# A change to a kernel

A Trainium2 kernel in raw Bass. Each change is traced through the code before it is run; then its result is given, and at the end why.

## The inputs

From the reference program:

~~~python
D_MODEL = 1024
BATCH = 1
SEQ = 256
DEPTH = 1
HEAD_DIM = 64
N_BRANCH = 4
BRANCH_WIDTH = D_MODEL // 2
SWA_HEADS = BRANCH_WIDTH // HEAD_DIM
SWA_KV_HEADS = SWA_HEADS // 4
SWA_WINDOW = 128
SWA_BLOCK = 128
CONV_CH = BRANCH_WIDTH
CONV_WIDTH = 31
FOX_HEADS = BRANCH_WIDTH // HEAD_DIM
FOX_QBLOCK = 128
FOX_FGATE_BIAS = 3.0
MOBA_HEADS = BRANCH_WIDTH // HEAD_DIM
MOBA_BLOCK = 256
MOBA_TOPK = 3
MOBA_QCHUNK = 128
D_FF = 2816
FFN_CONV_WIDTH = 3
REL_BUCKETS = 32
REL_MAX_DIST = 128
N_BIAS_HEADS = SWA_HEADS + MOBA_HEADS
EPS = 1e-6
NEG = -1e30
IN_SIZES = (
    SWA_HEADS * HEAD_DIM, SWA_KV_HEADS * HEAD_DIM, SWA_KV_HEADS * HEAD_DIM,
    2 * CONV_CH,
    FOX_HEADS * HEAD_DIM, FOX_HEADS * HEAD_DIM, FOX_HEADS * HEAD_DIM, FOX_HEADS,
    MOBA_HEADS * HEAD_DIM, MOBA_HEADS * HEAD_DIM, MOBA_HEADS * HEAD_DIM,
    N_BRANCH * D_MODEL,
)
D_IN = sum(IN_SIZES)
IN_SPLITS = tuple(int(s) for s in np.cumsum(IN_SIZES)[:-1])
CHUNK = 64
Q_BLOCK = 128
X_HEADS = 4
def setup_inputs(seed=0):
    out = dict(first_inputs(seed))
    for name, value in second_inputs(seed + 1).items():
        if name != "x":
            out[name + "_2"] = value
    return out
def setup_inputs(seed=0):
    import zlib
    import numpy as np
    out = dict(_drawn_inputs(seed))
    spreads = {}
    factors = {'sinks': 3.907,
     'lambda_k2_2': 3.256,
     'xattn_norm_g_2': 5.12,
     'mem_norm_g_2': 5.295,
     'b_gu_2': 47.185,
     'b_down_2': 54.216,
     'final_norm_g_2': 7.928,
     'ffn_norm_g_2': 6.332,
     'b_router_2': 8.0}
    for name, (base, spread) in spreads.items():
        noise = np.random.default_rng([zlib.crc32(name.encode()), seed]).standard_normal(out[name].shape)
        drawn = base * np.exp(spread * noise) if base else spread * noise
        out[name] = __import__('jax').numpy.asarray(drawn.astype(out[name].dtype))
    for name, factor in factors.items():
        out[name] = (out[name] * factor).astype(out[name].dtype)
    return out
~~~

## The kernel

This version passes the check below. Parts that the changes do not touch are left out, as marked.

~~~python
import math
from contextlib import ExitStack
import concourse.bass as bass
import numpy as np
from concourse import mybir
F32 = mybir.dt.float32
F32R = mybir.dt.float32r
I32 = mybir.dt.int32
ALU = mybir.AluOpType
ACT = mybir.ActivationFunctionType
AX = mybir.AxisListType
P = 128
S = 256
TT = S // P
D = 1024
KT = D // P
BR = D // 2
BT = BR // P
HD = 64
SWA_H, KV_H = 8, 2
# ... lines 21 to 31 left out
ROT, THETA = 16, 500000.0
LAM_INIT = 0.8 - 0.6 * math.exp(-0.3 * 0)
X_H, X_HD = 4, 256
POOL_W = (2, 4, 8, 16)
# ... lines 36 to 41 stand in the diff
OFF, _at = {}, 0
for _n, _s in SIZES.items():
# ... lines 44 to 47 left out
HIGHS = 2
AREAS = 29480
SMALL = 1848
def shape_constants():
    i = np.arange(P)
    parts = {}
# ... lines 54 to 65 left out
    base = (np.float32(THETA) ** (-np.arange(0, ROT, 2, dtype=np.float32) / np.float32(ROT))).astype(np.float32)
    for p in range(P):
        if p % HD < ROT:
            freq[p, 0] = base[(p % HD) % half]
# ... lines 70 to 75 stand in the diff
    inv = np.zeros((P, 4 * 16))
    for g, w in enumerate(POOL_W):
        inv[:, g * 16:(g + 1) * 16] = 1.0 / np.minimum(np.arange(16) + 1, w)
# ... lines 79 to 91 left out
        parts[name] = e
    where, at = {}, 0
# ... lines 94 to 96 left out
    return np.concatenate([np.asarray(a, np.float32) for a in parts.values()], axis=1), where
# ... lines 98 to 110 left out
        self.handle, self.by, self.count, self.at = handle, by, 0, {}
    def step(self, *name):
        self.count += self.by
        if name:
            self.at[name] = self.count
        return self.handle, self.by
    def mark(self, *name):
        self.at[name] = self.count
    def last(self):
        return self, self.count
# ... lines 121 to 125 left out
    def wait_ge(self, done, value):
        if self.passed.get(done, 0) < value:
            self.passed[done] = value
            self.engine.wait_ge(done.handle, value)
class Banks:
    def __init__(self):
        self.of = {}
        self.fresh()
    def fresh(self):
        self.idle, self.until = list(range(8)), [[] for _ in range(8)]
    def take(self, q, name):
        b = self.idle.pop(0)
        for done, step in self.until[b]:
            q.wait_ge(*done[step])
        self.of[name] = b
    def give(self, name, *until):
        b = self.of[name]
        self.until[b] = until
        self.idle.append(b)
class Split:
    def __init__(self, hi, lo):
        self.hi, self.lo = hi, lo
    def __getitem__(self, where):
        return Split(self.hi[where], self.lo[where])
def tiles(ap, n):
    return ap.rearrange("p (n s) -> p n s", n=n)
def hybrid_moe_program(nc, a, out, const_cols):
    ctx = ExitStack()
    with ctx:
# ... lines 155 to 157 left out
        over_pe, over_act, over_dve = (Done(sem(n)) for n in ("over_pe_done", "over_act_done", "over_dve_done"))
        def load_sem(name):
# ... lines 160 to 167 stand in the diff
        def at(name, col, n, parts=P, dt=F32):
            return nc.alloc_sbuf_tensor_at(name, [parts, n], dt, offset=BASE + 4 * col)[:, :]
        def rounded(name, col, n):
            return at(name + "_r", col, n, dt=F32R)
        n_const = sum(w for _, w in const_cols.values())
        CONST, COLS = 0, -(-n_const // 8) * 8
        X = COLS + 4 * P
        H = X + KT * S
# ... lines 176 to 192 left out
        diag_dram = nc.dram_tensor("diag_dram", (BIAS_H, TOEP), F32).ap()
        banks = Banks()
        def bank(name):
            return bank_t[banks.of.get(name, 0)]
        sm_at = [SML]
        def small(name, n, parts=P, dt=F32):
# ... lines 199 to 202 left out
        def C(name, p0=0, p1=P):
            c, w = const_cols[name]
            return const_sb[p0:p1, c:c + w]
        ident, ones = C("ident"), C("ones")
        rows = [
            [("ln1_g", a["ln1_g"][0], 8), ("b_gate", a["b_gate"][0], 32), ("conv_b", a["conv_b"][0], 4),
             ("conv_ln_g", a["conv_ln_g"][0], 4), ("conv_ln_b", a["conv_ln_b"][0], 4), ("ln2_g", a["ln2_g"][0], 8),
             ("ffn_b", a["ffn_conv_b"][0], 44), ("final_g", a["final_g"], 8)],
            [("tap0", a["ffn_conv_w"][0, 0], 44), ("tap1", a["ffn_conv_w"][0, 1], 44),
             ("attn_g", a["attn_norm_g_2"][0], 8), ("xattn_g", a["xattn_norm_g_2"][0], 8),
# ... lines 213 to 246 left out
        GATE = YT + 16 * S
        gate = tiles(at("gate", GATE, 32 * S), 32)
        QKV = GATE + 32 * S
        free = [QKV]
        def area(name, n, parts=P):
            c = free[0]
            free[0] += n
            assert free[0] <= AR + AREAS, (name, free[0] - AR - AREAS)
            return at(name, c, n, parts)
# ... lines 256 to 279 left out
        free[0] = QKV
# ... lines 281 to 292 left out
        free[0] = QKV
# ... lines 294 to 298 left out
        free[0] = GATE
        up, uq, uk = (tiles(area(n, BT * S), BT) for n in ("up", "uq", "uk"))
# ... lines 301 to 307 left out
        two = [at(f"two{i}", AR + 2 * S + i * (16 + S), 16 + S) for i in range(2)]
        rot_tmp = [at(f"rot_tmp{i}", AR + (5 + i) * S, S) for i in range(4)]
        cq, co = memt, mix
# ... lines 311 to 333 stand in the diff
        iota2 = C("iota2")
        y_sb = at("y_sb", H, TT * D).rearrange("p (t d) -> p t d", t=TT)
        w_in, w_in2, w_ckv, w_up, w_down = a["w_in"][0], a["w_in_2"][0], a["w_ckv_2"][0], a["w_up"][0], a["w_down"][0]
        w_gu, w_dn = a["w_gu_2"][0], a["w_down_2"][0]
# ... lines 338 to 413 left out
        def full_of(name):
            return slot_f[slot_of.get(name, "ring0")]
        def parts_of(name):
            return Split(high_r[split_at[name] % HIGHS], slot_r[slot_of.get(name, "ring0")])
        def landed(name):
            return slot_in[slot_of.get(name, "ring0")][("unit", name)]
# ... lines 420 to 435 left out
        MEM_STEPS = ((0, 1), (2, 3), (4, 5), (6, 7), ())
# ... lines 437 to 442 stand in the diff
            return dscore[head] if m == 0 else dscore[DIFF_H + head % 2]
        def engines_of(n):
            return (pe, act, dve) if n < NE else (over_pe, over_act, over_dve)
        def sq_by(norm, i):
            return act if i % 2 or norm in ("mem_g", "final_g", "attn_g") else dve
        def tensor_program(e):
            q = Waits(e)
            def matmul(o, lhs, rhs, start, stop):
                return e.matmul(o, lhs, rhs, start=start, stop=stop, skip_group_check=True)
# ... lines 452 to 455 left out
            def turn(name, src, ready, by):
                for i in range(4):
# ... lines 458 to 460 left out
                    for j in range(2):
                        for t in range(TT):
                            last = e.transpose(b[:, j * S + t * P:j * S + (t + 1) * P],
# ... lines 464 to 681 left out
                w = Split(*(tiles(t, 2) for t in (parts_of(("down", i)).hi, parts_of(("down", i)).lo)))
# ... lines 683 to 808 left out
            q.wait_ge(*wrt_in["wrt"])
            for t in range(TT):
                for k in range(KT):
                    q.wait_ge(*dve["h", "ffn_g", k])
# ... lines 813 to 828 stand in the diff
            matmul(b[:, 0:NE], C("tri"), mask[:, 0, :], True, True)
            matmul(b[:, NE:2 * NE], C("tri"), mask[:, 1, :], True, False)
            matmul(b[:, NE:2 * NE], ones, mask[:, 0, :], False, True)
# ... lines 832 to 920 stand in the diff
                o = Waits(e, q.passed)
                o.wait_ge(*over_dve["table"])
                e.transpose(b_pick[0:NE, 0:P], tbl[:, 0:NE], ident)
                e.transpose(b_pick[0:NE, P:2 * P], tbl[:, NE:2 * NE], ident)
                e.transpose(b_pick[0:NE, 2 * P:3 * P], T_START, ident)
                e.transpose(b_pick[0:NE, 3 * P:4 * P], T_END, ident).then_inc(*over_pe.step("table"))
                o.wait_ge(*over_dve["owner"])
                for t in range(TT):
# ... lines 929 to 941 stand in the diff
            e.dma_start(const_sb[:, 0:4 * P], a["consts"][:, 0:4 * P]).then_inc(*first_in.step("first"))
# ... lines 943 to 952 left out
            def load(q, name, transfers, used_by):
                slot, until = idle.pop(0)
                if until == "block2" or until == "moe":
                    after_all(q, until)
                elif until:
                    q.wait_ge(*until[0][until[1]])
                slot_of[name] = slot
                for view, src in transfers:
                    e.dma_start(view(slot_f[slot]), src).then_inc(*slot_in[slot].step("unit", name))
                idle.append((slot, (used_by, name if isinstance(name, tuple) else (name,))))
            for name, transfers in units.items():
# ... lines 964 to 969 left out
                load(q, name, transfers, pe)
            for slot in ("high0", "high1"):
# ... lines 972 to 994 stand in the diff
                e.dma_start(outv[:, t, :], y_sb[:, t, :]).then_inc(*out_stored.step("out", t))
            q.wait_ge(*out_stored["out", 1])
        def gpsimd_program(e):
# ... lines 998 to 1067 left out
            for g, win in enumerate(POOL_W):
# ... lines 1069 to 1083 left out
                q.wait_ge(*pool.last())
                e.tensor_tensor(o, o, u, ALU.subtract).then_inc(*pool.step("pooled", g))
            pool.mark("xattn start")
            pool.mark("cross start")
# ... lines 1088 to 1096 stand in the diff
            def af(o, i, f, **k):
                return e.activation(o, i, f, **k)
# ... lines 1099 to 1110 left out
            def evac(name, dst, src, step, scale=None):
                q.wait_ge(*pe[step])
                if scale is None:
                    af(dst, src, ACT.Copy).then_inc(*act.step(*name))
                else:
                    af(dst, src, ACT.Copy, scale=scale).then_inc(*act.step(*name))
# ... lines 1117 to 1357 left out
            for two_heads in ((0, 1), (2, 3)):
# ... lines 1359 to 1372 left out
                for head in two_heads:
                    q.wait_ge(*dve["cheads", head])
                    af(mix_s.hi[:, 2 * head:2 * head + 2, :], co[:, 2 * head:2 * head + 2, :], ACT.Copy).then_inc(
                        *act.step("co hi", head))
            act.mark("ffn start")
            add_residual("co", "ffn_g")
# ... lines 1379 to 1423 stand in the diff
                    *act.step("out squares", t))
            for t in range(TT):
                q.wait_ge(*act["out squares", t])
                af(scal[:, 8 + t:9 + t], scal[:, 8 + t:9 + t], ACT.Sqrt, bias=eps_col[EPS2]).then_inc(*act.step("out root", t))
        def vector_program(e):
            q = Waits(e)
            split_done = [0]
            def tt(o, i, j, op):
                return e.tensor_tensor(o, i, j, op)
            def ts(o, i, s1, op1, s2=None, op2=None):
                if op2 is None:
                    return e.tensor_scalar(o, i, s1, None, op1)
                return e.tensor_scalar(o, i, s1, s2, op1, op2)
            def stt(o, i, s, j, op1, op2):
                return e.scalar_tensor_tensor(out=o, in0=i, scalar=s, in1=j, op0=op1, op1=op2)
            def own():
                q.wait_ge(*dve.last())
            def ahead(name, more=1):
                for u in split_order[split_done[0]:split_at[name] + more + 1]:
                    split_done[0] += 1
                    hi, full, lo = high_r[split_at[u] % HIGHS], full_of(u), parts_of(u).lo
# ... lines 1445 to 1450 left out
            def evac(name, dst, src, step):
                q.wait_ge(*pe[step])
                e.tensor_copy(dst, src).then_inc(*dve.step(*name))
# ... lines 1454 to 1489 left out
                e.tensor_copy(diag_sb[i], bank(f"diag{i}")[0:(SWA_H, MOBA_H)[i], 0:TOEP]).then_inc(*dve.step("diag", i))
# ... lines 1491 to 1815 left out
            def spread(c):
                return c.broadcast_to([P, TT, NE])
            per_token = scal[:, 0:3 * TT].rearrange("p (n t o) -> p n t o", n=3, o=1)
            left, total = per_token[:, 0, :, :], per_token[:, 2, :, :]
# ... lines 1820 to 1835 left out
            for t in range(TT):
                e.tensor_tensor_scan(tmp2[:, t, :], ones[:, 0:NE], tmp[:, t, :], 0.0, ALU.mult, ALU.add).then_inc(*dve.step())
            own()
            tt(tmp2, tmp2, spread(left), ALU.is_le).then_inc(*dve.step())
            own()
# ... lines 1841 to 1874 stand in the diff
                if n:
                    q.wait_ge(*engines_of(n - 1)[1]["tanh", n - 1])
                    q.wait_ge(*engines_of(n - 1)[0]["hT", n - 1])
                ts(ga, b_gate[:, :], LIMIT, ALU.min).then_inc(*mine.step("gate in", n))
                ts(upv, b_up[:, :], LIMIT, ALU.min, -LIMIT, ALU.max).then_inc(*mine.step("up in", n))
                q.wait_ge(*mine.last())
                stt(upv, upv, 1.0, ga, ALU.add, ALU.mult).then_inc(*mine.step())
# ... lines 1882 to 1895 stand in the diff
                def mine():
                    o.wait_ge(*over_dve.last())
# ... lines 1898 to 1918 left out
                e.tensor_copy(T_TURNED, b[0:NE, :]).then_inc(*over_dve.step())
                mine()
                ts(T_OWNER, iota2[0:NE, 0:OVER], T_TURNED[:, 384:385], ALU.is_lt).then_inc(*over_dve.step())
# ... lines 1922 to 1940 stand in the diff
                for c in range(2):
                    cs = slice(c * 512, (c + 1) * 512)
                    q.wait_ge(*act["x_tok", t, c])
                    tt(x_tok[:, t, cs], bank(("y", 2 * t + c))[:, :], x_tok[:, t, cs], ALU.add).then_inc(*dve.step("sum", t))
            q.wait_ge(*fg_in["fg"])
            for t in range(TT):
# ... lines 1947 to 1950 left out
                stt(y_sb[:, t, :], x_tok[:, t, :], r, fg_row, ALU.mult, ALU.mult).then_inc(*dve.step("out", t))
        for p, blank in ((tensor_program, pe), (sync_program, None), (gpsimd_program, pool), (scalar_program, act),
# ... lines 1953 to 1959 stand in the diff
        block = ctx.enter_context(nc.Block())
        @block.sync
        def _(e):
            sync_program(e)
        @block.gpsimd
        def _(e):
            gpsimd_program(e)
        @block.scalar
        def _(e):
            scalar_program(e)
        @block.tensor
        def _(e):
            tensor_program(e)
        @block.vector
        def _(e):
# ... lines 1975 to 1995 left out
~~~

## The check

Each version is built for the chip and then run in the instruction-level simulator with its race detector on. The run must end, and the outputs must be finite and agree with the reference within bounds. A version can fail by a data race, a semaphore race, a deadlock, NaN or inf, wrong values, a read of memory that it has not written, or a refusal by the build. The simulator fills memory that was never written with NaN and refuses most reads of bytes that still belong to an earlier tile.

## Change 1, to the kernel above

~~~diff
--- before.py
+++ after.py
@@ -36,6 +36,7 @@
 NE, TOPK = 32, 4
 ALPHA, LIMIT = 1.702, 7.0
 CAP = 64
+BATCH = 4
 OVER = S * TOPK // (CAP + 1)
 TOEP = 384
 SIZES = dict(qa=512, ka=128, va=128, ub=1024, qc=512, kc=512, vc=512, fc=8, qd=512, kd=512, vd=512, gz=4 * D)
@@ -70,6 +71,8 @@
     parts["freq"] = freq
     parts["iota2"] = np.tile(np.arange(CAP), (P, 2))
     parts["part"] = i[:, None]
+    parts["slot"] = i[:, None] % CAP
+    parts["owners"] = np.concatenate([(i[:, None] // 64 == c) & (i[:, None] % NE == np.arange(NE)) for c in range(2)], axis=1)
     q, k = P + i[:, None], np.arange(S)[None, :]
     parts["causal"] = np.where(k <= q, 0.0, NEG)
     parts["chunk1"] = np.where(k // CHUNK <= q // CHUNK, 0.0, NEG)
@@ -160,8 +163,8 @@
             return Done(sem(name + "_landed"), 16)
         first_in, x_in, rest_in, rows_in, relb_in, bfg_in, sinks_in, wfc_in, lams_in, wrt_in, brt_in, pos_in = (
             load_sem(n) for n in ("first", "x", "rest", "rows", "relb", "bfg", "sinks", "wfc", "lams", "wrt", "brt", "pos"))
-        diag_out, fox_in, mem_in, bgu_in, bdn_in, fg_in, out_stored = (
-            load_sem(n) for n in ("diag", "fox", "mem", "bgu", "bdn", "fg", "out"))
+        diag_out, fox_in, mem_in, bias_landed, bdn_in, fg_in, out_stored = (
+            load_sem(n) for n in ("diag", "fox", "mem", "bias", "bdn", "fg", "out"))
         rows_ins = [rows_in] + [load_sem(f"rows{i}") for i in (1, 2, 3)]
         toep_in = [load_sem(f"toep{i}") for i in range(8)]
         BASE = -(-nc.sbuf_base // 64) * 64
@@ -311,23 +314,45 @@
         es = [at(f"es{i}", GATE + i * 512, 512) for i in range(2)]
         ps = [at(f"ps{i}", GATE + (2 + i) * 512, 512) for i in range(2)]
         free[0] = AR
-        h_tok, x_tok = (area(n, TT * D).rearrange("p (t d) -> p t d", t=TT) for n in ("h_tok", "x_tok"))
+        x_tok = area("x_tok", TT * D).rearrange("p (t d) -> p t d", t=TT)
+        HTOK = free[0]
+        ht_hi, ht_lo = (tiles(rounded(n, HTOK + i * TT * D, TT * D), TT) for i, n in enumerate(("h_tok_hi", "h_tok_lo")))
+        free[0] += 2 * TT * D
         def expert_table(name, n=NE):
             return area(name, TT * n).rearrange("p (t n) -> p t n", t=TT)
-        logit, mask, tmp, tmp2, gates_x, pos_x, shift_x = (
-            expert_table(n) for n in ("logit", "mask", "tie", "tie2", "gates_x", "pos_x", "shift_x"))
+        logit, mask, tmp, tmp2, gates_x, shift_x = (
+            expert_table(n) for n in ("logit", "mask", "tie", "tie2", "gates_x", "shift_x"))
         top8 = expert_table("top8", 8)
+        POS_ROWS = free[0]
+        pos_rows, gate_rows = expert_table("pos_rows", 2 * NE), expert_table("gate_rows", 2 * NE)
+        gate_rows_r = rounded("gate_rows", POS_ROWS + TT * 2 * NE, TT * 2 * NE).rearrange("p (t n) -> p t n", t=TT)
+        pos_x = pos_rows[:, :, 0:NE]
         cnt, scal = area("cnt", NE), area("scal", 16)
         gates_e = area("gates_e", S)[0:NE, :]
-        bgu, bdn = area("bgu", 2 * D)[0:NE, :], area("bdn", D)[0:NE, :]
+        bdn = area("bdn", D)[0:NE, :]
         fg_row = area("fg_row", D)
-        xg = [area(f"xg{i}", 512) for i in range(2)]
-        sel = [area(f"sel{i}", 256).rearrange("p (t n) -> p t n", t=TT) for i in range(2)]
-        selg = [area(f"selg{i}", 256).rearrange("p (t n) -> p t n", t=TT) for i in range(2)]
-        seT = [area(f"seT{i}", 256) for i in range(2)]
+        def rounded_area(name, n):
+            free[0] += n
+            return rounded(name, free[0] - n, n)
+        rows_e = rounded_area("rows_e", 2 * S)[0:2 * NE, :]
+        owners = rounded_area("owners", 2 * NE).rearrange("p (c n) -> p c n", c=2)
+        BIAS = free[0]
+        bias_r = rounded_area("bias", D)
+        bias_f = at("bias_sums", BIAS, D)
+        bias_of = [rounded_area(f"bias_of{i}", 2 * CAP) for i in range(2)]
+        SEL = free[0]
+        sel = rounded_area("sel", TT * BATCH * CAP).rearrange("p (t n) -> p t n", t=TT)
+        sel_f = at("sel_f", SEL, TT * P).rearrange("p (t n) -> p t n", t=TT)
+        seT = [rounded_area(f"seT{i}", S) for i in range(2)]
+        xg = [tiles(at(f"xg{i}", c, KT * BATCH * CAP), KT) for i, c in enumerate((H, X))]
+        GA = free[0]
         ga, upv, th_e = (area(n, 512) for n in ("ga", "upv", "th_e"))
+        bias_in = at("bias_in", GA, D)
         hbT = area("hbT", 512)
-        yb = [area(f"yb{i}", 512) for i in range(2)]
+        YB = free[0]
+        y_hi, y_lo = rounded_area("y_hi", 512), rounded_area("y_lo", 512)
+        y_hi_f = at("y_hi_f", YB, 512)
+        gate_s, gate_junk = area("gate_s", 8), area("gate_junk", S)
         tbl = area("tbl", 880)
         LAST_SLOT = AR + AREAS - 6 * SLOT
         assert free[0] <= LAST_SLOT
@@ -437,6 +462,8 @@
         NORM_START = {"ln2_g": "ln2 start", "xattn_g": "xattn start", "ffn_g": "ffn start"}
         T_START, T_END = tbl[:, 192:224], tbl[:, 160:192]
         T_TURNED, T_OWNER = tbl[0:NE, 256:768], tbl[0:NE, 768:768 + OVER]
+        T_PLACES = tbl[:, 800:800 + 4 * OVER].rearrange("p (t n) -> p t n", n=OVER)
+        T_OWNERS = tbl[:, 864:864 + OVER]
         def stat_of(kind, n):
             return stats[2 * KINDS.index(kind) + n % 2]
         def dmap(head, m):
@@ -813,16 +840,16 @@
                     m = matmul(bank("router")[:, t * NE:(t + 1) * NE], h[:, k, t * P:(t + 1) * P], wrt[:, k, :], k == 0, k == KT - 1)
             m.then_inc(*pe.step("router"))
             banks.give("router", (dve, "logits"))
-            def turn_back(name, src):
+            def turn_back(name, src, until):
                 for t in range(TT):
                     for c in range(2):
                         banks.take(q, (name, t, c))
                         for j in range(4):
                             m = e.transpose(bank((name, t, c))[:, j * P:(j + 1) * P], src[:, 4 * c + j, t * P:(t + 1) * P], ident)
                         m.then_inc(*pe.step(name, t, c))
-                        banks.give((name, t, c), (act, (name, t, c)))
-            turn_back("h_tok", h)
-            turn_back("x_tok", x)
+                        banks.give((name, t, c), *until(t, c))
+            turn_back("h_tok", h, lambda t, c: ((act, ("h_tok hi", t, c)), (dve, ("h_tok lo", t, c))))
+            turn_back("x_tok", x, lambda t, c: ((act, ("x_tok", t, c)),))
             banks.take(q, "counts")
             b = bank("counts")
             q.wait_ge(*dve["mask"])
@@ -832,89 +859,114 @@
             matmul(b[:, 2 * NE:3 * NE], ones, mask[:, 0, :], True, False)
             matmul(b[:, 2 * NE:3 * NE], ones, mask[:, 1, :], False, True).then_inc(*pe.step("counts"))
             banks.give("counts", (dve, "counts"))
-            banks.take(q, "gates")
-            q.wait_ge(*dve["gates"])
-            for t in range(TT):
-                m = e.transpose(bank("gates")[0:NE, t * P:(t + 1) * P], gates_x[:, t, :], ident)
-            m.then_inc(*pe.step("gates"))
-            banks.give("gates", (dve, "gates_e"))
             for name in (*(("y", i) for i in range(4)), "b gate", "b up", "b down", "b pick"):
                 banks.take(q, name)
             y_acc = [bank(("y", i)) for i in range(4)]
             b_gate, b_up, b_down, b_pick = (bank("b " + n) for n in ("gate", "up", "down", "pick"))
             sides = [(slice(0, CAP), 0), (slice(CAP, 2 * CAP), 512)]
-            def pick(q, n):
-                mine, acts, dves = engines_of(n)
-                q.wait_ge(*dves["sel", n])
-                q.wait_ge(*act["h_tok", 1, 1])
+            def pick(batch, r, into):
+                q.wait_ge(*dve["sel", batch])
+                for j in range(2):
+                    k = 2 * r + j
+                    for i, part in enumerate((ht_hi, ht_lo)):
+                        for t in range(TT):
+                            q.wait_ge(*((act, dve)[i][("h_tok hi", "h_tok lo")[i], t, k // 4]))
+                            m = matmul(into[:, j * S:(j + 1) * S], part[:, t, k * P:(k + 1) * P], sel[:, t, :],
+                                       i == 0 and t == 0, i == 1 and t == TT - 1)
+                m.then_inc(*pe.step("pick", batch, r))
+            def rows_of(n):
+                q.wait_ge(*act["expert rows"])
+                q.wait_ge(*act["owners"])
+                if 1 <= n <= NE - BATCH:
+                    q.wait_ge(*act["xg", (n - 1) // BATCH + 1, (n - 1) % BATCH])
                 if n:
-                    q.wait_ge(*engines_of(n - 1)[1]["seT", n - 1])
-                for k in range(KT):
-                    for t in range(TT):
-                        m = matmul(b_pick[:, k * CAP:(k + 1) * CAP], h_tok[:, t, k * P:(k + 1) * P], sel[n % 2][:, t, 0:CAP],
-                                   t == 0, t == TT - 1)
-                m.then_inc(*mine.step("pick", n))
-                q.wait_ge(*acts["xg", n])
-                for t in range(TT):
-                    m = e.transpose(b_pick[:, t * P:(t + 1) * P], selg[n % 2][:, t, :], ident)
-                m.then_inc(*mine.step("selT", n))
-            def gate_up(q, n, onehot):
-                mine, acts, dves = engines_of(n)
+                    q.wait_ge(*dve["slot gate", n - 1])
+                matmul(b_pick[:, :], owners[0:2 * NE, 0, n:n + 1].broadcast_to([2 * NE, P]), rows_e, True, True).then_inc(
+                    *pe.step("rows", n))
+            def bias(n):
                 if n:
-                    q.wait_ge(*engines_of(n - 1)[2]["up in", n - 1])
-                q.wait_ge(*bgu_in["bgu"])
+                    q.wait_ge(*dve["up in", n - 1])
+                q.wait_ge(*pool["bias of", n])
+                for i, bk in enumerate((b_gate, b_up)):
+                    matmul(bk[:, :], bias_of[n % 2], bias_r[:, i * 512:(i + 1) * 512], True, False)
+            def gate_up(q, n, k, lhs):
+                g = full_of(("gu", n, k))
+                q.wait_ge(*landed(("gu", n, k)))
                 for bk, base in ((b_gate, 0), (b_up, D)):
                     for rows_, c in sides:
-                        matmul(bk[rows_, :], onehot.broadcast_to([NE, CAP]), bgu[:, c + base:c + base + 512], True, False)
-                q.wait_ge(*acts["xg", n])
-                for k in range(KT):
-                    g = full_of(("gu", n, k))
-                    q.wait_ge(*landed(("gu", n, k)))
-                    for bk, base in ((b_gate, 0), (b_up, D)):
-                        for rows_, c in sides:
-                            m = matmul(bk[rows_, :], xg[n % 2][:, k * CAP:(k + 1) * CAP], g[:, c + base:c + base + 512], False,
-                                       k == KT - 1)
-                    m.then_inc(*mine.step("gu", n, k))
-            def down(q, n):
+                        m = matmul(bk[rows_, :], lhs, g[:, c + base:c + base + 512], False, k == KT - 1)
+                m.then_inc(*engines_of(n)[0].step("gu", n, k))
+            def turn_hidden(q, n):
                 mine, acts, dves = engines_of(n)
                 q.wait_ge(*dves["expert glu", n])
                 if n:
-                    q.wait_ge(*engines_of(n - 1)[1]["y", n - 1])
+                    before = engines_of(n - 1)
+                    q.wait_ge(*before[1]["y hi", n - 1])
+                    q.wait_ge(*before[2]["y lo", n - 1])
                 for j in range(4):
                     m = e.transpose(b_down[:, j * P:(j + 1) * P], upv[:, j * P:(j + 1) * P], ident)
                 m.then_inc(*mine.step("hT", n))
+            def down(q, n, u):
+                mine, acts, dves = engines_of(n)
                 q.wait_ge(*acts["hbT", n])
-                for u in range(KT // 2):
-                    wv = tiles(full_of(("dn", n, u)), 2)
-                    q.wait_ge(*landed(("dn", n, u)))
-                    for kk in range(2):
-                        f = 2 * u + kk
-                        lhs = hbT[:, f % 4 * P + f // 4 * CAP:f % 4 * P + (f // 4 + 1) * CAP]
-                        for rows_, c in sides:
-                            m = matmul(b_down[rows_, :], lhs, wv[:, kk, c:c + 512], f == 0, f == KT - 1)
-                    m.then_inc(*mine.step("dn", n, u))
-            def scatter(q, n, last=False):
+                wv = tiles(full_of(("dn", n, u)), 2)
+                q.wait_ge(*landed(("dn", n, u)))
+                for kk in range(2):
+                    f = 2 * u + kk
+                    lhs = hbT[:, f % 4 * P + f // 4 * CAP:f % 4 * P + (f // 4 + 1) * CAP]
+                    for rows_, c in sides:
+                        m = matmul(b_down[rows_, :], lhs, wv[:, kk, c:c + 512], f == 0, f == KT - 1)
+                m.then_inc(*mine.step("dn", n, u))
+            def scatter(q, n):
                 mine, acts, dves = engines_of(n)
-                q.wait_ge(*acts["y", n])
-                for t in range(TT):
-                    for c in range(2):
-                        m = matmul(y_acc[2 * t + c][:, :], seT[n % 2][c * CAP:(c + 1) * CAP, t * P:(t + 1) * P],
-                                   yb[n % 2][c * CAP:(c + 1) * CAP, :], False, last)
+                q.wait_ge(*dves["seT", n])
+                q.wait_ge(*acts["y hi", n])
+                q.wait_ge(*dves["y lo", n])
+                for part in (y_hi, y_lo):
+                    for t in range(TT):
+                        for c in range(2):
+                            rs = slice(c * CAP, (c + 1) * CAP)
+                            m = matmul(y_acc[2 * t + c][:, :], seT[n % 2][rs, t * P:(t + 1) * P], part[rs, :], False, False)
                 m.then_inc(*mine.step("scatter", n))
-            pick(q, 0)
-            for n in range(NE):
-                gate_up(q, n, ident[0:NE, n:n + 1])
-                if n:
-                    scatter(q, n - 1)
-                else:
+            for r in range(BATCH):
+                pick(0, r, y_acc[r])
+            for n in range(NE + 1):
+                if n < NE:
+                    bias(n)
+                    for k in (0, 1):
+                        q.wait_ge(*act["xg", n // BATCH, k // 2])
+                        gate_up(q, n, k, xg[n // BATCH % 2][:, k, n % BATCH * CAP:(n % BATCH + 1) * CAP])
+                if n == 0:
+                    q.wait_ge(*dve["gate rows"])
+                    for t in range(TT):
+                        m = e.transpose(b_down[0:NE, t * P:(t + 1) * P], gates_x[:, t, :], ident)
+                    m.then_inc(*pe.step("gates"))
+                    for i, src in enumerate((pos_rows, gate_rows)):
+                        for t in range(TT):
+                            m = e.transpose(b_pick[0:2 * NE, i * S + t * P:i * S + (t + 1) * P], src[:, t, :], ident)
+                    m.then_inc(*pe.step("expert rows"))
                     q.wait_ge(*bdn_in["bdn"])
                     q.wait_ge(*dve["gates_e"])
+                    for r in range(BATCH):
+                        q.wait_ge(*act["xg", 0, r])
                     for t in range(TT):
                         for c in range(2):
                             matmul(y_acc[2 * t + c][:, :], gates_e[:, t * P:(t + 1) * P], bdn[:, c * 512:(c + 1) * 512], True, False)
-                if n + 1 < NE:
-                    pick(q, n + 1)
-                down(q, n)
+                if n >= 2:
+                    scatter(q, n - 2)
+                if n < NE:
+                    rows_of(n)
+                if n:
+                    turn_hidden(q, n - 1)
+                for k in range(2, KT):
+                    if n < NE:
+                        q.wait_ge(*act["xg", n // BATCH, k // 2])
+                        gate_up(q, n, k, xg[n // BATCH % 2][:, k, n % BATCH * CAP:(n % BATCH + 1) * CAP])
+                    if n and k >= 4:
+                        down(q, n - 1, k - 4)
+                if n < NE - BATCH:
+                    q.wait_ge(*dve["slot gate", n])
+                    pick(n // BATCH + 1, n % BATCH, b_pick)
             scatter(q, NE - 1)
             q.wait_ge(*dve["flag"])
             with e.If(e.value_load(flag_sb[0:1, 0:1], min_val=0, max_val=S) > 0):
@@ -929,13 +981,36 @@
                     matmul(b_pick[:, t * OVER:(t + 1) * OVER], T_TURNED[:, t * P:(t + 1) * P], T_OWNER, True, True)
                 for t in range(TT):
                     matmul(b_pick[:, (2 + t) * OVER:(3 + t) * OVER], gates_e[:, t * P:(t + 1) * P], T_OWNER, True, True)
+                for j in range(4):
+                    matmul(b_pick[j * NE:(j + 1) * NE, 5 * OVER:6 * OVER], ident[0:NE, 0:NE], T_OWNER, True, True)
                 matmul(b_pick[0:1, 4 * OVER:5 * OVER], C("part", 0, NE), T_OWNER, True, True).then_inc(*over_pe.step("owners"))
+                o.wait_ge(*over_dve["table used"])
                 for i in range(OVER):
                     n = NE + i
-                    o.wait_ge(*over_dve["table used"])
-                    pick(o, n)
-                    gate_up(o, n, T_OWNER[:, i:i + 1])
-                    down(o, n)
+                    o.wait_ge(*over_dve["sel", n])
+                    for k in range(KT):
+                        for p, part in enumerate((ht_hi, ht_lo)):
+                            for t in range(TT):
+                                m = matmul(b_pick[:, k * CAP:(k + 1) * CAP], part[:, t, k * P:(k + 1) * P], sel[:, t, 0:CAP],
+                                           p == 0 and t == 0, p == 1 and t == TT - 1)
+                    m.then_inc(*over_pe.step("pick", n))
+                    o.wait_ge(*over_act["xg", n])
+                    for t in range(TT):
+                        e.transpose(b_pick[:, t * P:(t + 1) * P], sel_f[:, t, :], ident)
+                    for t in range(TT):
+                        m = matmul(b_pick[:, S:S + 1], sel_f[:, t, :], T_PLACES[:, 2 + t, i:i + 1], t == 0, t == TT - 1)
+                    m.then_inc(*over_pe.step("selT", n))
+                    if i:
+                        o.wait_ge(*over_dve["up in", n - 1])
+                    for j, bk in enumerate((b_gate, b_up)):
+                        for c, (rows_, _) in enumerate(sides):
+                            matmul(bk[rows_, :], T_OWNERS[rows_, i:i + 1].broadcast_to([CAP, CAP]), bias_f[rows_, j * 512:(j + 1) * 512],
+                                   True, False)
+                    for k in range(KT):
+                        gate_up(o, n, k, xg[0][:, k, 0:CAP])
+                    turn_hidden(o, n)
+                    for u in range(KT // 2):
+                        down(o, n, u)
                     scatter(o, n)
         def sync_program(e):
             q = Waits(e)
@@ -972,23 +1047,28 @@
                 idle.append((slot, "moe"))
             for slot in ("h_hi", "memt", "last"):
                 idle.append((slot, "moe"))
-            def expert_weights(q, n, gu, dn):
+            def load_gu(q, n, k, src):
+                load(q, ("gu", n, k), [(lambda s: s, src)], engines_of(n)[0])
+            def load_dn(q, n, u, src):
+                load(q, ("dn", n, u), [(lambda s: tiles(s, 2), src)], engines_of(n)[0])
+            for n in range(NE + 1):
                 for k in range(KT):
-                    load(q, ("gu", n, k), [(lambda s: s, gu(k))], engines_of(n)[0])
-                for u in range(KT // 2):
-                    load(q, ("dn", n, u), [(lambda s: tiles(s, 2), dn(u))], engines_of(n)[0])
-            for n in range(NE):
-                expert_weights(q, n, lambda k: w_gu[n, k * P:(k + 1) * P, :],
-                               lambda u: w_dn[n, u * 256:(u + 1) * 256, :].rearrange("(k p) n -> p k n", p=P))
+                    if n < NE:
+                        load_gu(q, n, k, w_gu[n, k * P:(k + 1) * P, :])
+                    if n and k >= 4:
+                        u = k - 4
+                        load_dn(q, n - 1, u, w_dn[n - 1, u * 256:(u + 1) * 256, :].rearrange("(k p) n -> p k n", p=P))
             q.wait_ge(*dve["flag"])
             with e.If(e.value_load(flag_sb[0:1, 0:1], min_val=0, max_val=S) > 0):
                 o = Waits(e, q.passed)
                 o.wait_ge(*over_dve["owners"])
                 for i in range(OVER):
                     own = e.value_load(flag_sb[0:1, 1 + i:2 + i], min_val=0, max_val=NE - 1)
-                    expert_weights(o, NE + i, lambda k: w_gu[bass.ds(own, 1), k * P:(k + 1) * P, :].rearrange("o p n -> (o p) n"),
-                                   lambda u: w_dn[bass.ds(own, 1), u * 256:(u + 1) * 256, :]
-                                   .rearrange("o (k p) n -> p (o k) n", p=P))
+                    for k in range(KT):
+                        load_gu(o, NE + i, k, w_gu[bass.ds(own, 1), k * P:(k + 1) * P, :].rearrange("o p n -> (o p) n"))
+                    for u in range(KT // 2):
+                        load_dn(o, NE + i, u, w_dn[bass.ds(own, 1), u * 256:(u + 1) * 256, :]
+                                .rearrange("o (k p) n -> p (o k) n", p=P))
             outv = out[0].rearrange("(t p) d -> p t d", p=P)
             for t in range(TT):
                 q.wait_ge(*dve["out", t])
@@ -1088,9 +1168,27 @@
             pool.mark("ffn start")
             pool.mark("moe")
             after_all(q, "moe")
-            e.dma_start(bgu, a["b_gu_2"][0]).then_inc(*bgu_in.step("bgu"))
+            for c in range(2):
+                for part in range(2):
+                    r0 = (2 * c + part) * NE
+                    e.dma_start(bias_in[r0:r0 + NE, :].rearrange("e (g x) -> e g x", g=2),
+                                a["b_gu_2"][0].rearrange("e (g x) -> e g x", g=2)[:, :, c * 512:(c + 1) * 512]).then_inc(
+                                    *bias_landed.step("bias"))
             e.dma_start(bdn, a["b_down_2"][0]).then_inc(*bdn_in.step("bdn"))
             e.dma_start(fg_row, a["final_norm_g_2"].rearrange("(o n) -> o n", o=1).broadcast_to([P, D])).then_inc(*fg_in.step("fg"))
+            q.wait_ge(*act["bias hi"])
+            for c in range(2):
+                rs = slice((2 * c + 1) * NE, (2 * c + 2) * NE)
+                if c:
+                    q.wait_ge(*pool.last())
+                e.tensor_tensor(bias_r[rs, :], bias_in[rs, :], bias_r[rs, :], ALU.subtract).then_inc(*pool.step("bias lo"))
+            q.wait_ge(*act["owners"])
+            q.wait_ge(*pool["bias lo"])
+            for n in range(NE):
+                if n >= 2:
+                    q.wait_ge(*pe["gu", n - 2, 0])
+                e.tensor_copy(bias_of[n % 2].rearrange("p (c s) -> p c s", c=2),
+                              owners[:, :, n:n + 1].broadcast_to([P, 2, CAP])).then_inc(*pool.step("bias of", n))
         def scalar_program(e):
             q = Waits(e)
             split_done = [0]
@@ -1379,45 +1477,57 @@
             root("ffn_g", EPS2, "xattn_g")
             act.mark("moe")
             after_all(q, "moe")
-            for name, dst in (("h_tok", h_tok), ("x_tok", x_tok)):
-                for t in range(TT):
-                    for c in range(2):
-                        evac((name, t, c), dst[:, t, c * 512:(c + 1) * 512], bank((name, t, c))[:, :], (name, t, c))
+            for t in range(TT):
+                for c in range(2):
+                    evac(("h_tok hi", t, c), ht_hi[:, t, c * 512:(c + 1) * 512], bank(("h_tok", t, c))[:, :], ("h_tok", t, c))
+            for t in range(TT):
+                for c in range(2):
+                    evac(("x_tok", t, c), x_tok[:, t, c * 512:(c + 1) * 512], bank(("x_tok", t, c))[:, :], ("x_tok", t, c))
             q.wait_ge(*dve["shifted"])
             af(gates_x, shift_x, ACT.Exp).then_inc(*act.step("gates exp"))
+            af(owners, C("owners").rearrange("p (c n) -> p c n", c=2), ACT.Copy).then_inc(*act.step("owners"))
+            q.wait_ge(*bias_landed["bias"])
+            af(bias_r, bias_in, ACT.Copy).then_inc(*act.step("bias hi"))
             b_gate, b_up, b_down, b_pick = (bank("b " + n) for n in ("gate", "up", "down", "pick"))
-            def pick(q, n):
-                pes, mine, dves = engines_of(n)
-                q.wait_ge(*pes["pick", n])
-                if n >= 2:
-                    q.wait_ge(*engines_of(n - 2)[0]["gu", n - 2, 7])
-                    q.wait_ge(*engines_of(n - 2)[0]["scatter", n - 2])
-                af(xg[n % 2], b_pick[:, :], ACT.Copy).then_inc(*mine.step("xg", n))
-                q.wait_ge(*pes["selT", n])
-                af(seT[n % 2], b_pick[:, 0:S], ACT.Copy, scale=0.5).then_inc(*mine.step("seT", n))
+            def chosen(batch, r, src):
+                q.wait_ge(*pe["pick", batch, r])
+                af(xg[batch % 2][:, 2 * r:2 * r + 2, :], tiles(src[:, :], 2), ACT.Copy).then_inc(*act.step("xg", batch, r))
             def tanh(q, n):
                 pes, mine, dves = engines_of(n)
                 q.wait_ge(*dves["gate in", n])
                 af(th_e, ga, ACT.Tanh, scale=ALPHA / 2).then_inc(*mine.step("tanh", n))
-            def down(q, n):
+            def hidden(q, n):
                 pes, mine, dves = engines_of(n)
                 q.wait_ge(*pes["hT", n])
                 af(hbT, b_down[:, :], ACT.Copy).then_inc(*mine.step("hbT", n))
+            def weighted(q, n):
+                pes, mine, dves = engines_of(n)
                 q.wait_ge(*pes["dn", n, 3])
-                af(yb[n % 2], b_down[:, :], ACT.Copy).then_inc(*mine.step("y", n))
-            pick(q, 0)
-            for n in range(NE):
-                tanh(q, n)
-                if n + 1 < NE:
-                    pick(q, n + 1)
-                down(q, n)
+                q.wait_ge(*dves["slot gate", n])
+                af(y_hi, b_down[:, :], ACT.Copy, scale=gate_s[:, n % 4:n % 4 + 1]).then_inc(*mine.step("y hi", n))
+            for r in range(BATCH):
+                chosen(0, r, bank(("y", r)))
+            evac(("expert rows",), rows_e, b_pick[0:2 * NE, :], ("expert rows",))
+            for n in range(NE + 1):
+                if n:
+                    hidden(q, n - 1)
+                if n < NE:
+                    tanh(q, n)
+                if n:
+                    weighted(q, n - 1)
+                if n < NE - BATCH:
+                    chosen(n // BATCH + 1, n % BATCH, b_pick)
             q.wait_ge(*dve["flag"])
             with e.If(e.value_load(flag_sb[0:1, 0:1], min_val=0, max_val=S) > 0):
                 o = Waits(e, q.passed)
                 for n in range(NE, NE + OVER):
-                    pick(o, n)
+                    o.wait_ge(*over_pe["pick", n])
+                    af(xg[0][:, :, 0:CAP], tiles(b_pick[:, :], KT), ACT.Copy).then_inc(*over_act.step("xg", n))
+                    o.wait_ge(*over_pe["selT", n])
+                    af(seT[n % 2], b_pick[:, 0:S], ACT.Copy).then_inc(*over_act.step("seT", n))
                     tanh(o, n)
-                    down(o, n)
+                    hidden(o, n)
+                    weighted(o, n)
             for t in range(TT):
                 q.wait_ge(*dve["sum", t])
                 af(y_sb[:, t, :], x_tok[:, t, :], ACT.Square, accum_out=scal[:, 8 + t:9 + t], scale=D ** -0.5).then_inc(
@@ -1841,34 +1951,58 @@
             tt(tmp, tmp2, tmp, ALU.mult).then_inc(*dve.step())
             own()
             tt(mask, mask, tmp, ALU.add).then_inc(*dve.step("mask"))
-            own()
-            q.wait_ge(*act["gates exp"])
-            tt(gates_x, gates_x, mask, ALU.mult).then_inc(*dve.step())
-            own()
-            e.tensor_reduce(total, gates_x, AX.X, ALU.add).then_inc(*dve.step())
-            own()
-            e.reciprocal(total, total).then_inc(*dve.step())
-            own()
-            tt(gates_x, gates_x, spread(total), ALU.mult).then_inc(*dve.step("gates"))
+            def low_h(c):
+                for t in range(TT):
+                    part = slice(c * 512, (c + 1) * 512)
+                    q.wait_ge(*act["h_tok hi", t, c])
+                    tt(ht_lo[:, t, part], bank(("h_tok", t, c))[:, :], ht_hi[:, t, part], ALU.subtract).then_inc(
+                        *dve.step("h_tok lo", t, c))
+            def select(batch):
+                es = slice(batch * BATCH, (batch + 1) * BATCH)
+                for t in range(TT):
+                    tt(sel[:, t, :].rearrange("p (e s) -> p e s", e=BATCH),
+                       iota2[:, 0:CAP].rearrange("p (e s) -> p e s", e=1).broadcast_to([P, BATCH, CAP]),
+                       pos_x[:, t, es].rearrange("p (e s) -> p e s", s=1).broadcast_to([P, BATCH, CAP]), ALU.is_equal).then_inc(
+                           *dve.step("sel", batch))
+            low_h(0)
+            e.memset(pos_rows[:, :, NE:2 * NE], 0.0).then_inc(*dve.step())
             q.wait_ge(*pe["counts"])
             b = bank("counts")
             stt(pos_x, b[:, 0:TT * NE].rearrange("p (t n) -> p t n", t=TT), 1.0, mask, ALU.add, ALU.mult).then_inc(*dve.step())
             own()
             ts(pos_x, pos_x, -1.0, ALU.add).then_inc(*dve.step("positions"))
+            own()
+            select(0)
+            low_h(1)
             e.tensor_copy(cnt, b[:, 2 * NE:3 * NE]).then_inc(*dve.step("counts"))
             own()
             e.tensor_reduce(scal[:, 6:7], cnt, AX.X, ALU.max).then_inc(*dve.step())
             own()
             ts(flag_sb[:, 0:1], scal[:, 6:7], -float(CAP), ALU.add, 0.0, ALU.max).then_inc(*dve.step("flag"))
-            evac(("gates_e",), gates_e, bank("gates")[0:NE, 0:S], ("gates",))
-            b_gate, b_up = bank("b gate"), bank("b up")
-            def pick(q, n, pos, gate_of):
-                mine = engines_of(n)[2]
+            q.wait_ge(*act["gates exp"])
+            tt(gates_x, gates_x, mask, ALU.mult).then_inc(*dve.step())
+            own()
+            e.tensor_reduce(total, gates_x, AX.X, ALU.add).then_inc(*dve.step())
+            own()
+            e.reciprocal(total, total).then_inc(*dve.step())
+            own()
+            tt(gates_x, gates_x, spread(total), ALU.mult).then_inc(*dve.step("gates"))
+            own()
+            ts(gate_rows_r[:, :, 0:NE], gates_x, 0.5, ALU.mult).then_inc(*dve.step())
+            own()
+            stt(gate_rows[:, :, NE:2 * NE], gates_x, 0.5, gate_rows_r[:, :, 0:NE], ALU.mult, ALU.subtract).then_inc(
+                *dve.step("gate rows"))
+            b_gate, b_up, b_down, b_pick = (bank("b " + n) for n in ("gate", "up", "down", "pick"))
+            evac(("gates_e",), gates_e, b_down[0:NE, 0:S], ("gates",))
+            def places(n):
+                q.wait_ge(*pe["rows", n])
                 if n >= 2:
-                    q.wait_ge(*engines_of(n - 2)[0]["selT", n - 2])
-                for t in range(TT):
-                    ts(sel[n % 2][:, t, :], iota2, pos(t), ALU.is_equal).then_inc(*mine.step("sel", n))
-                    ts(selg[n % 2][:, t, :], iota2, pos(t), ALU.is_equal, gate_of(t), ALU.mult).then_inc(*mine.step("sel", n))
+                    q.wait_ge(*pe["scatter", n - 2])
+                ts(seT[n % 2], b_pick[:, 0:S], C("slot"), ALU.is_equal).then_inc(*dve.step("seT", n))
+                own()
+                tt(gate_junk, b_pick[:, S:2 * S], seT[n % 2], ALU.mult).then_inc(*dve.step())
+                own()
+                e.tensor_reduce(gate_s[:, n % 4:n % 4 + 1], gate_junk, AX.X, ALU.add).then_inc(*dve.step("slot gate", n))
             def glu_of(q, n):
                 pes, acts, mine = engines_of(n)
                 q.wait_ge(*pes["gu", n, 7])
@@ -1882,14 +2016,19 @@
                 q.wait_ge(*mine.last())
                 q.wait_ge(*acts["tanh", n])
                 stt(upv, th_e, 1.0, upv, ALU.add, ALU.mult).then_inc(*mine.step("expert glu", n))
-            def pick_expert(n):
-                pick(q, n, lambda t: pos_x[:, t, n:n + 1], lambda t: gates_x[:, t, n:n + 1])
-            q.wait_ge(*dve["positions"])
-            pick_expert(0)
-            for n in range(NE):
-                glu_of(q, n)
-                if n + 1 < NE:
-                    pick_expert(n + 1)
+            def low_y(q, n):
+                pes, acts, mine = engines_of(n)
+                q.wait_ge(*acts["y hi", n])
+                stt(y_lo, b_down[:, :], gate_s[:, n % 4:n % 4 + 1], y_hi_f, ALU.mult, ALU.subtract).then_inc(*mine.step("y lo", n))
+            for n in range(NE + 1):
+                if n < NE:
+                    if n % BATCH == 0 and n + BATCH < NE:
+                        q.wait_ge(*pe["pick", n // BATCH, BATCH - 1])
+                        select(n // BATCH + 1)
+                    places(n)
+                    glu_of(q, n)
+                if n:
+                    low_y(q, n - 1)
             q.wait_ge(*dve["flag"])
             with e.If(e.value_load(flag_sb[0:1, 0:1], min_val=0, max_val=S) > 0):
                 o = Waits(e, q.passed)
@@ -1922,19 +2061,28 @@
                 mine()
                 stt(T_OWNER, iota2[0:NE, 0:OVER], T_TURNED[:, 256:257], T_OWNER, ALU.is_ge, ALU.mult).then_inc(*over_dve.step("owner"))
                 o.wait_ge(*over_pe["owners"])
-                bpos = tbl[:, 800:800 + 4 * OVER].rearrange("p (t n) -> p t n", n=OVER)
+                bpos = T_PLACES
                 e.tensor_copy(bpos, b[:, 0:4 * OVER].rearrange("p (t n) -> p t n", n=OVER)).then_inc(*over_dve.step())
                 for t in range(TT):
                     mine()
                     stt(bpos[:, t, :], iota2[:, 0:OVER], -float(CAP), bpos[:, t, :], ALU.mult, ALU.add).then_inc(*over_dve.step())
                     mine()
                     ts(bpos[:, t, :], bpos[:, t, :], -1.0, ALU.add).then_inc(*over_dve.step())
+                e.tensor_copy(T_OWNERS, b[:, 5 * OVER:6 * OVER]).then_inc(*over_dve.step())
                 e.tensor_copy(flag_sb[0:1, 1:1 + OVER], b[0:1, 4 * OVER:5 * OVER]).then_inc(*over_dve.step("owners"))
                 over_dve.mark("table used")
                 mine()
                 for i in range(OVER):
-                    pick(o, NE + i, lambda t: bpos[:, t, i:i + 1], lambda t: bpos[:, 2 + t, i:i + 1])
-                    glu_of(o, NE + i)
+                    n = NE + i
+                    if i:
+                        o.wait_ge(*over_pe["selT", n - 1])
+                    for t in range(TT):
+                        ts(sel[:, t, 0:P], iota2, bpos[:, t, i:i + 1], ALU.is_equal).then_inc(*over_dve.step("sel", n))
+                    o.wait_ge(*over_act["seT", n])
+                    ts(gate_s[:, n % 4:n % 4 + 1], b[:, S:S + 1], 0.5, ALU.mult).then_inc(*over_dve.step("slot gate", n))
+                    over_dve.mark("seT", n)
+                    glu_of(o, n)
+                    low_y(o, n)
                 o.wait_ge(*over_pe["scatter", NE + OVER - 1])
             q.wait_ge(*pe["scatter", NE - 1])
             for t in range(TT):
@@ -1953,7 +2101,7 @@
                          (vector_program, dve)):
             p(Blank())
         for d in (pe, act, dve, pool, over_pe, over_act, over_dve, first_in, x_in, rest_in, relb_in, bfg_in, sinks_in, wfc_in,
-                  lams_in, wrt_in, brt_in, pos_in, diag_out, fox_in, mem_in, bgu_in, bdn_in, fg_in, out_stored, *rows_ins,
+                  lams_in, wrt_in, brt_in, pos_in, diag_out, fox_in, mem_in, bias_landed, bdn_in, fg_in, out_stored, *rows_ins,
                   *toep_in, *slot_in.values()):
             d.count = 0
         banks.fresh()
~~~

### Trace

1. Hunks in order.
- `BATCH = 4`; constants `slot` [128,1] and `owners` [128,64].
- `bgu_in` becomes `bias_landed`.
- SBUF: `h_tok` becomes F32R `ht_hi`/`ht_lo`. New: `pos_rows`, `gate_rows`, `gate_rows_r`, `rows_e`, `owners`, `bias_r`/`bias_f`, `bias_of`, `sel`/`sel_f`, `y_hi`/`y_lo`, `gate_s`, `gate_junk`. `xg` moves onto `H` and `X`; `bias_in` lies over `GA`.
- `T_PLACES`, `T_OWNERS` in `tbl`.
- TensorE: `turn_back` takes `until`; bank "gates" goes; new `pick`, `rows_of`, `bias`, `gate_up`, `turn_hidden`, `down`, `scatter`; loop to `NE + 1`; overflow rewritten.
- Sync: loads interleave `gu n` with `dn n-1`.
- GpSimd: four bias DMAs, `bias lo`, `bias of`.
- ScalarE: `h_tok hi`, `owners`, `bias hi`, `chosen`, `hidden`, `weighted`.
- VectorE: `low_h`, `select`, `gate rows`, `places`, `low_y`, overflow.
- Reset list renames the semaphore.

2. Space. Words from `AR`: 2048 + 4096 (tokens), 384 + 16 + 256 + 48 + 256 (tables), 2048 (`bdn`, `fg_row`), 512 + 64 + 1024 + 256, 512 + 512 (`sel`, `seT`), 1536 + 512 + 1024, 264 + 880, total 16248. The old list sums to 14432. The limit is 29408 − 6·`SLOT` (the program sets `AREAS = 53184 - AR` in lines left out); `SLOT` is not printed, but `g[:, c + base:c + base + 512]` reaches 2048 words, giving 17120. The margin is 872 words, 3488 bytes (64992 against 68480). It fits if `SLOT` is 2048. The constants grow by 65 columns; the SBUF total cannot be formed. `T_PLACES` is 800:860, `T_OWNERS` 864:879, inside 880.

3. Banks. The eight final takes empty `idle`, so each waits on its bank's last `until`: `h_tok hi` and `h_tok lo`, `x_tok`, `counts`. VectorE reaches `low_h(1)` and `counts` needing `pe["counts"]` and ScalarE's `h_tok hi`. The "counts" take itself: after the router, eight turn-back takes use seven other banks plus the router's; "counts" gets the bank of `("h_tok",0,0)` if all eight were idle, and waits for `h_tok lo 0 0`, written by `low_h(0)` before `q.wait_ge(*pe["counts"])`. No cycle. `low_h` waits for `act["h_tok hi", t, c]`, so the two readers of a bank never overlap.

4. `xg` over `h` and `x`. `xg[0]` is first written after `pe["pick",0,r]`, which follows the transposes of `h` on TensorE; the Trainium skill, PSUM page, states matmuls complete in program order, and its TensorE page counts a transpose as a matmul. `xg[1]` is written at n=0, later still. Rewrite of `xg[0]` for batch 2 starts at n=4 after `pick(2,0)`; batch 0's last reader is `gate_up` n=3. Closed by `pe["pick", batch, r]`. The read of k-slices of batch 1 at n=4 waits `act["xg",1,k//2]`, all issued by n=3.

5. `b_pick` in the main loop. n=0: `expert rows` transposes, ScalarE evacuates, `rows_of(0)` waits `act["expert rows"]`; `places(0)` reads after `pe["rows",0]`; `pick(1,0)` waits `dve["slot gate",0]`; `chosen` reads; `rows_of(1)` waits `act["xg",1,0]`. n=28 waits `xg 7,3`, written at n=27. n=29..31 wait `slot gate n-1`. Every hand-over is ordered. `select(b+1)` waits `pick b,3` before overwriting `sel`.

6. `b_down`. The gates transpose at n=0 is read at `gates_e`, which TensorE awaits before the `y_acc` start matmuls. `turn_hidden(m)` waits `y hi` and `y lo` of m−1; `down` waits `hbT`; `low_y` waits `y hi`. Single `y_hi`: `weighted(m)` waits `dn m 3`, which in iteration m+1 follows `scatter(m-1)`. `low_y(m)` inherits that order through `y hi`. `hbT` rewrite follows `hT`, after the earlier `down`.

7. Deadlock. TensorE iteration n: `bias(n)` needs `up in n-1`, which needs `gu n-1 7` and `hT n-2`, both earlier. `scatter(n-2)` needs `y lo n-2`, run on VectorE after `glu_of(n-1)`, which needs `tanh n-1`, preceded on ScalarE by `hidden(n-2)`: all from iteration n−1. `chosen` at the end of ScalarE iteration n−1 needs a pick that needs only `slot gate n-1`. Loads follow consumption order gu 0..3, gu4, dn0, … gu7, dn3. No cycle appears.

8. `bias_in` over `ga` and `upv`. `glu_of(0)` writes `ga` after `gu 0 7`, after `bias(0)`, after `pool["bias of",0]`, after `bias lo`, after `bias hi`. Four DMAs share `bias_landed`, and the wait uses the last count, 64. `bias_of[n%2]` rewrite waits `gu n-2 0`, which follows `bias(n-2)`. `gate_junk` and `gate_s` reuse are covered by the `own()` waits and, for ScalarE's read of `gate_s`, by `low_y`'s wait for `y hi`.

9. Values. `owners[p,c,e]` selects partitions with p//64==c and p%32==e, so `bias_of` adds the hi and lo rows of half c; `bias_r[:, i*512:]` takes g=i. `rows_of` sums pos + 0 and gate hi + lo. `seT` compares with `p % 64`; 0.5 sits in the gate rows. Overflow uses `T_OWNERS` rows alike. The arithmetic matches the old form. `start` on the second half of a pick bank clears bits only after the first group ended.

10. Written-before-read by name. `gate_rows_r[:, :, 0:NE]` is written as F32R and read by the transpose through fp32 `gate_rows` as `src[:, t, :]`; columns 0:32 are never written under that name. The same holds for `y_hi_f`, `sel_f`, `bias_f`. The bytes are written and ordered; whether the tensors count as distinct tiles rests on lines not printed (`slot_f`/`slot_r` definitions). `pos_rows[:, :, NE:]` has its memset, ordered through `own()`.

11. Operand legality. `bias_r[rs]` and `bias_in[rs]` start at the same partition, 32 or 96. `low_h`, `places`, `low_y` each take one PSUM tensor input. `scatter` uses F32R operands starting at partitions 0 and 64 into different banks. In `rows_of` the stationary operand is F32R with step 0 and 64 rows. The overflow matmul into `b_pick[j*NE:(j+1)*NE, 75:90]` starts at partitions 0, 32, 64, 96, which the Trainium skill, TensorE page, lists as tile positions; it is fp32 with 15 columns. The overflow pick uses F32R with a full 128-partition output and 64 columns. GpSimd writes F32R and touches no PSUM. No printed rule forbids these, and none confirms the F32R cases; that stays open.

12. Overflow ordering. The first `sel[:, t, 0:P]` write follows `over_pe["owners"]`. `seT` is read by ScalarE, then VectorE reads `b[:, S:S+1]` after `over_act["seT", n]`. The next pick into `b_pick` follows `scatter(o, n)`, which waits the `seT` mark, placed after `slot gate`. `T_OWNERS` precedes the `table used` mark. The `seT[n%2]` rewrite waits `selT n`, after `scatter n-2`. The table transposes into `b_pick` follow `scatter(31)`, which waits `y lo 31`, later than `slot gate 31`.

13. Weighing. No unordered access, cycle or index error follows from the printed lines. The riskiest new access is the `b_pick` hand-over, closed by `q.wait_ge(*act["xg", (n - 1) // BATCH + 1, (n - 1) % BATCH])`. Open risks, in the order met: a build refusal over F32R operands, then the fp32 alias reads of step 10. The forecast is a pass, with modest confidence.

Verdict before the run: it passes the check (chance of passing: 52 in 100).

### Result

The version read memory that it had not written, or went out of bounds.

~~~text
RuntimeError: Attempt to read data for sbuf tensor y_hi_f_212 (id: 169) accessed memory that's potentially conflicting with
  - y_hi_r_210 (line 172, 
~~~

## Trying a fix

Step 10 found it: `y_hi_f_212` (id 169) reads bytes written only as `y_hi_r_210`; line 172 belongs to the latter, and the message is cut there. `sel_f` and `bias_f` repeat the slip; `sel_f[:, 1, :]` also starts 128 words before `sel[:, 1, :]`.

~~~diff
--- before.py
+++ after.py
@@ -337,11 +337,9 @@
         rows_e = rounded_area("rows_e", 2 * S)[0:2 * NE, :]
         owners = rounded_area("owners", 2 * NE).rearrange("p (c n) -> p c n", c=2)
-        BIAS = free[0]
         bias_r = rounded_area("bias", D)
-        bias_f = at("bias_sums", BIAS, D)
+        bias_f = at("bias_sums", X, D)
         bias_of = [rounded_area(f"bias_of{i}", 2 * CAP) for i in range(2)]
-        SEL = free[0]
         sel = rounded_area("sel", TT * BATCH * CAP).rearrange("p (t n) -> p t n", t=TT)
-        sel_f = at("sel_f", SEL, TT * P).rearrange("p (t n) -> p t n", t=TT)
+        sel_f = area("sel_f", TT * P).rearrange("p (t n) -> p t n", t=TT)
         seT = [rounded_area(f"seT{i}", S) for i in range(2)]
         xg = [tiles(at(f"xg{i}", c, KT * BATCH * CAP), KT) for i, c in enumerate((H, X))]
@@ -350,7 +348,5 @@
         bias_in = at("bias_in", GA, D)
         hbT = area("hbT", 512)
-        YB = free[0]
         y_hi, y_lo = rounded_area("y_hi", 512), rounded_area("y_lo", 512)
-        y_hi_f = at("y_hi_f", YB, 512)
         gate_s, gate_junk = area("gate_s", 8), area("gate_junk", S)
         tbl = area("tbl", 880)
@@ -2020,5 +2016,5 @@
                 pes, acts, mine = engines_of(n)
                 q.wait_ge(*acts["y hi", n])
-                stt(y_lo, b_down[:, :], gate_s[:, n % 4:n % 4 + 1], y_hi_f, ALU.mult, ALU.subtract).then_inc(*mine.step("y lo", n))
+                stt(y_lo, b_down[:, :], gate_s[:, n % 4:n % 4 + 1], y_hi, ALU.mult, ALU.subtract).then_inc(*mine.step("y lo", n))
             for n in range(NE + 1):
                 if n < NE:
@@ -2070,4 +2066,5 @@
                     ts(bpos[:, t, :], bpos[:, t, :], -1.0, ALU.add).then_inc(*over_dve.step())
                 e.tensor_copy(T_OWNERS, b[:, 5 * OVER:6 * OVER]).then_inc(*over_dve.step())
+                e.tensor_copy(bias_f, bias_r).then_inc(*over_dve.step())
                 e.tensor_copy(flag_sb[0:1, 1:1 + OVER], b[0:1, 4 * OVER:5 * OVER]).then_inc(*over_dve.step("owners"))
                 over_dve.mark("table used")
@@ -2079,4 +2076,5 @@
                     for t in range(TT):
                         ts(sel[:, t, 0:P], iota2, bpos[:, t, i:i + 1], ALU.is_equal).then_inc(*over_dve.step("sel", n))
+                        ts(sel_f[:, t, :], iota2, bpos[:, t, i:i + 1], ALU.is_equal).then_inc(*over_dve.step("sel", n))
                     o.wait_ge(*over_act["seT", n])
                     ts(gate_s[:, n % 4:n % 4 + 1], b[:, S:S + 1], 0.5, ALU.mult).then_inc(*over_dve.step("slot gate", n))
~~~

`low_y` now reads `y_hi` under its written name, as `low_h` reads `ht_hi`. `sel_f` costs 256 of the 872 spare words and is written beside `sel`. `bias_f` takes the bytes of `xg[1]`, whose last reader, `gu 31 7`, VectorE has awaited; `table used` covers the copy. `gate_rows` has a write of its own and was read before this failure. The overflow branch may hide a second fault, so a pass is likelier than not. Chance of passing: 66 in 100.

The patched version passed the check.

The run confirms that `low_y` may read `y_hi` by its own name; the version was not run on a chip. For `y_hi` only the check changes. For `sel_f` a real stride fault is cured, at 256 words and two more writes per overflow expert; `bias_f` gains a copy. No run tested those hunks alone, and nothing printed shows whether the passing run took the overflow branch, where both lie. The "872 spare words" hold only if `SLOT` is 2048. `gate_rows_r` still overlaps `gate_rows`.

## Why change 1 failed

The check's rule decides: most reads of bytes that still belong to another tile are refused, whatever orders them, and this one was. Before the change `yb` had one name. By the code only the checker objects to `y_hi_f`: offset, size and order are right (not run on a chip).

`sel_f` has a second fault: a view must name the words that the writes filled. `sel[:, 1, 0:P]` is written at words 256 to 383, so the overflow transposes and the gate matmul would read stale words 128 to 255.

The trace in hindsight. Step 10 left the alias open: "whether the tensors count as distinct tiles rests on lines not printed". The deciding lines were printed: `at` calls `nc.alloc_sbuf_tensor_at(name, ...)`, so each name is its own tensor, and the check states its refusal. The read lies in the main loop, so it occurs whether or not the overflow branch is taken. Step 13 still listed it only as an open risk, called the ordered `b_pick` hand-over the riskiest new access, and forecast a pass.

Step 10's "The bytes are written and ordered" misses the fault in `sel_f[:, 1, :]`: its stride is 128 words against 256 for `sel`, so it reads words that the main loop's last `select` filled and the overflow branch does not write. Step 9's "The arithmetic matches the old form" therefore fails for the overflow branch, and so does step 13's "No unordered access, cycle or index error follows from the printed lines".

Step 10 treated `gate_rows` as the same case, yet its transposes ran earlier and were not refused. The patched version leaves that alias and passes.

Step 2's "The old list sums to 14432" is a miscount: the sum is 15472. The new total of 16248 holds for the failing version, and so does its margin of 872 words if `SLOT` is 2048. Step 12's "`seT` is read by ScalarE" is a slip: ScalarE reads `b_pick` and writes `seT`; the order that the step draws from it holds.

To carry over. When a change allocates a second tensor at the offset of another, such as an fp32 name over an F32R buffer, find the write under that second name before its first read, and check that both views name the same words. Most reads under a name that is only ever read, while its bytes are written under another, are refused by the simulator even when a semaphore orders the access.
